# A change to a kernel

A Trainium2 kernel in raw Bass. Each change is traced through the code before it is run; then its result is given, and at the end why.

## The inputs

From the reference program:

~~~python
D_MODEL = 1024
BATCH = 1
SEQ = 256
DEPTH = 2
N_EVEN = (DEPTH + 1) // 2
N_ODD = DEPTH // 2
D_FF = 2816
N_MOD = 9
EPS = 1e-6
ATT_HEADS = 4
ATT_QK_DIM = 64
ATT_V_DIM = 2 * ATT_QK_DIM
QK_COLS = ATT_HEADS * 2 * ATT_QK_DIM
ATT_WIDTH = ATT_HEADS * ATT_V_DIM
Q_BLOCK = 128
POOL_WINDOWS = (2, 4, 8, 16)
POOL_GROUPS = len(POOL_WINDOWS)
POOL_WIDTH = D_MODEL // 2
POOL_GROUP_DIM = POOL_WIDTH // POOL_GROUPS
AB_IN_WIDTH = 2 * QK_COLS + ATT_WIDTH + POOL_WIDTH
MIX_WIDTH = ATT_WIDTH + POOL_WIDTH
CONV_WIDTH = D_MODEL
CONV_K = 3
DN_HEADS = 4
DN_HEAD_DIM = 128
DN_KEY_DIM = DN_HEADS * DN_HEAD_DIM
DN_VAL_DIM = DN_HEADS * DN_HEAD_DIM
DN_CONV = 4
DN_CHUNK = 64
CV_CHANNELS = 512
CV_KERNEL = 31
MLA_HEADS = 4
MLA_Q_LORA = 384
MLA_KV_LORA = 256
MLA_NOPE = 128
MLA_ROPE = 64
MLA_V = 128
ATTN_BLOCK = 128
ROPE_THETA = 10000.0
N_BRANCHES = 3
DEEPNORM_ALPHA = (2 * DEPTH) ** 0.25
DEEPNORM_BETA = (8 * DEPTH) ** -0.25
NORM_EPS = 1e-5
D_IN = sum(IN_SIZES)
def setup_inputs(seed=0):
    out = dict(first_inputs(seed))
    for name, value in second_inputs(seed + 1).items():
        if name != "x":
            out[name + "_2"] = value
    return out
def setup_inputs(seed=0):
    import zlib
    import numpy as np
    out = dict(_drawn_inputs(seed))
    spreads = {}
    factors = {'qk_norm_g': 3.956,
     'lambda_q1': 8.0,
     'lambda_q2': 2.885,
     'subln_g': 2.708,
     'b_gate_2': 8.0,
     'dn_a_log_2': 4.011,
     'dn_dt_bias_2': 3.927,
     'dn_norm_w_2': 8.0,
     'cv_glu_b_2': 8.0,
     'cv_dw_b_2': 8.0,
     'cv_ln_g_2': 8.0,
     'cv_ln_b_2': 8.0,
     'cv_b_pw2_2': 8.0,
     'mla_q_norm_w_2': 8.0,
     'mla_w_uq_2': 2.761,
     'mla_kv_norm_w_2': 8.0}
    for name, (base, spread) in spreads.items():
        noise = np.random.default_rng([zlib.crc32(name.encode()), seed]).standard_normal(out[name].shape)
        drawn = base * np.exp(spread * noise) if base else spread * noise
        out[name] = jnp.asarray(drawn.astype(out[name].dtype))
    for name, factor in factors.items():
        out[name] = (out[name] * factor).astype(out[name].dtype)
    return out
~~~

## The kernel

This version passes the check below. Parts that the changes do not touch are left out, as marked.

~~~python
import math
from contextlib import ExitStack
import concourse.bass as bass
from concourse import mybir
F32 = mybir.dt.float32
F32R = mybir.dt.float32r
BF16 = mybir.dt.bfloat16
I32 = mybir.dt.int32
ALU = mybir.AluOpType
ACT = mybir.ActivationFunctionType
AX = mybir.AxisListType.X
ds = bass.ds
P = 128
T = 256
TT = T // P
D = 1024
KT = D // P
DFF = 2816
PAIRS = DFF // 256
RING = 3
CH = 2048
HEADS = 4
QK_DIM = 64
A_EPS = 1e-6
# ... lines 25 to 41 left out
KR_AB = 72
# ... lines 43 to 47 left out
def block_kernel(nc, a, out):
    keep = ExitStack()
    with keep:
# ... lines 51 to 60 left out
        y_hi = sb("y_hi", [P, KT, T], F32R)
        y_lo = sb("y_lo", [P, KT, T], F32R)
        work = sb("work", [P, KT, T])
# ... lines 64 to 67 left out
        ident = sb("ident", [P, P])
# ... lines 69 to 73 left out
        ident_b = sb("ident_b", [P, P], BF16)
        cmask_b = sb("cmask_b", [P, P], BF16)
# ... lines 76 to 82 left out
        probs = sb("probs", [P, 2, 2, T])
        weights = sb("weights", [P, T])
        turned = sb("turned", [P, 2, P])
        sums = sb("sums", [P, 8, 2])
        negmax = sb("negmax", [P, 8, 2])
        recips = sb("recips", [P, 8, 2])
# ... lines 89 to 122 left out
        inv_count = carve(4, T)
        pool_w = carve(4, P)
# ... lines 125 to 127 left out
        a_cols = carve(85)
# ... lines 129 to 141 left out
        qk = carve(8, T)
        v_tok = carve(TT, 512)
# ... lines 144 to 184 left out
        par = flat(out_sb)
# ... lines 186 to 192 left out
        ps = keep.enter_context(nc.psum_tensor("ps", [P, 8, 512], F32))
# ... lines 194 to 236 left out
        evac = sem("evac")
        y_made = sem("y_made")
        y_hi_ready = sem("y_hi_ready")
# ... lines 240 to 242 left out
        at_probs = sem("at_probs")
        at_weights = sem("at_weights")
        at_turned = sem("at_turned")
        at_copied = sem("at_copied")
        at_out = sem("at_out")
        hd_sq = sem("hd_sq")
# ... lines 249 to 254 left out
        pooled = sem("pooled")
        pool_mm = sem("pool_mm")
# ... lines 257 to 339 left out
            return [j for j in range(width) if (m0 + j) % 3 == 2]
        def ordered_blocks(grp):
            return gate_blocks(grp) + col_blocks(grp)
        def gates_before(grp):
            return 2 * sum(len(gate_blocks(g)) for g in range(1, grp))
        def landing(grp, u):
            n = GROUPS[grp][2] + u
# ... lines 347 to 352 stand in the diff
            return 6 + 3 * l + j
        def at_half(c, t, half):
            return 4 * c + (2 * t + half + 1)
        def acc_count(c, t):
            return (0, 0, 2, 3, 5, 7, 8)[c] + (t + 1)
        def acc_count_b(l, j, t):
            return l * 5 + (10 + (0, 2, 3)[j] + t + 1)
# ... lines 360 to 374 left out
        def _(sp):
# ... lines 376 to 380 left out
            def load(src, kt, wait=True):
                s = slot_free(wait)
                n = src.shape[-1]
                dst = raw[s][:, 0:kt * n].rearrange("p (k n) -> p k n", k=kt)
                if kt > 1:
                    sp.dma_start(dst[:, kt // 2:kt, :], src[:, kt // 2:kt, :]).then_inc(landed[s], 16)
                    sp.dma_start(dst[:, 0:kt // 2, :], src[:, 0:kt // 2, :]).then_inc(landed[s], 16)
                else:
                    sp.dma_start(dst[:, :, 0:n // 2], src[:, :, 0:n // 2]).then_inc(landed[s], 16)
                    sp.dma_start(dst[:, :, n // 2:n], src[:, :, n // 2:n]).then_inc(landed[s], 16)
                at.n += 1
            def load_gu(wg, wu, start, half, wait=True):
                s = slot_free(wait)
                dst = raw[s][:].rearrange("p (k n) -> p k n", k=4)
                ks = slice(4 * half, 4 * half + 4)
                sp.dma_start(dst[:, :, 0:256], cols_of(wg, start)[:, ks, :]).then_inc(landed[s], 16)
                sp.dma_start(dst[:, :, 256:512], cols_of(wu, start)[:, ks, :]).then_inc(landed[s], 16)
# ... lines 398 to 411 left out
            def ffn_rest(wg, wu, wd, c, gains=None):
# ... lines 413 to 427 left out
                src = rows_of(wd, PAIRS - 1)
                dst = raw_d.rearrange("p (k n) -> p k n", k=2)
                sp.dma_start(dst[:, 0:1, :], src[:, 0:1, :]).then_inc(d_landed, 16)
                sp.dma_start(dst[:, 1:2, :], src[:, 1:2, :]).then_inc(d_landed, 16)
# ... lines 432 to 434 left out
            def ln_gains(l, j):
                for i, part in enumerate("gb"):
                    sp.dma_start(gain_shift[:, i, :], bc(a[f"ln{j + 1}_{part}_2"][ds(l, 1), :], (P, D)))\
# ... lines 438 to 447 left out
            def mix_a1():
                w = a["w_in_c"][0]
                for part in (1, 2, 0):
                    load(cols_of(w, part * D), KT)
                base = at.turns
                with sp.Fori(0, 3) as j:
                    at.turns = base + j
                    for part in (1, 2, 0):
                        load(cols_of(w, j * 256 + (part * D + 256)), KT)
# ... lines 457 to 461 left out
            def load_kr_ab(w):
                s = slot_free(True)
                dst = raw[s][:, 0:KT * KR_AB].rearrange("p (k n) -> p k n", k=KT)
                sp.dma_start(dst[:, :, 0:64], cols_of(w, C_KR, 64)).then_inc(landed[s], 16)
                sp.dma_start(dst[:, :, 64:KR_AB], cols_of(w, C_AB, 8)).then_inc(landed[s], 16)
# ... lines 467 to 475 left out
            for lo_, hi_, src in rows:
                sp.dma_start(a_rows[lo_:hi_, :], src).then_inc(params_in, 16)
# ... lines 478 to 525 left out
        def _(pool):
# ... lines 527 to 581 left out
            pool.dma_start(pool_w[:, :, :], a["pool_w"].rearrange("o g c d -> c (o g) d")).then_inc(params2_in, 16)
# ... lines 583 to 600 left out
            def windows():
                pool.wait_ge(evac, 8)
                for n, width in enumerate(WINDOWS):
                    half = width // 2
                    src = u_in if n == 0 else win[(n + 1) % 2]
                    dst = win[n % 2]
# ... lines 607 to 612 left out
                last.then_inc(pooled, 1)
# ... lines 614 to 708 left out
        def _(pe):
            at = Place()
            def take(j=0):
                pe.wait_ge(lo_ready, at.count(-j) + 1)
                return (at.n + j) % RING
            def used(last):
                last.then_inc(chunk_used, 1)
                at.n += 1
# ... lines 717 to 720 left out
            def cols_chunk(bank, vh, vl, kt=KT, n=256, waits=None, order=None, first=0):
# ... lines 722 to 725 left out
                for m in range(n // P):
                    dst = ps[:, bank + m // 2, T * (m % 2):T * (m % 2) + T]
# ... lines 728 to 765 left out
            def turn_hid(tiles):
                for t in tiles:
                    for k in range(2):
                        at_ = (2 * t + k) * P
                        last = pe.transpose(ps[:, 2, at_:at_ + P], hid[:, at_:at_ + P], ident[:])
# ... lines 771 to 786 left out
            def ffn(f, c, src, src_next, grp=None, params=None):
# ... lines 788 to 792 left out
                def pair(i, first=False, with_gates=False):
                    s = take()
# ... lines 795 to 797 left out
                    used(gate_up(s, 0, 1))
# ... lines 799 to 801 left out
                    s = take()
                    gate_up(s, 1, 0).then_inc(gu_ready, 1)
                    used(gate_up(s, 1, 1))
                    if with_gates:
                        gates(1)
                    s = take()
                    pe.wait_ge(hid_lo_ready, f * 12 + i)
                    down(*rows_in(s), 0, first)
                    used(down(*rows_in(s), 1, first))
                    if with_gates:
                        gates(2)
                s0 = take()
                x_ready(c, 0, 0)
                gate_up(s0, 0, 0)
                turn_x(c, 1, src)
                s1 = take(1)
# ... lines 818 to 820 left out
                used(gate_up(s0, 0, 1))
                x_ready(c, 1, 1)
                used(gate_up(s1, 1, 1))
# ... lines 824 to 835 left out
                sa = take()
# ... lines 837 to 840 left out
                sb_ = take(1)
# ... lines 842 to 845 left out
                sd = take(2)
# ... lines 847 to 850 left out
                used(gate_up(sa, 0, 1))
# ... lines 852 to 857 left out
                used(gate_up(sb_, 1, 1))
                used(down(*rows_in(sd), 1))
# ... lines 860 to 867 left out
            def mixer_start(c, src):
                repeat_last(20)
                turn_x(c, 1, src)
                repeat_last(22)
                x_ready(c, 1, 1)
            def out_rows(s, ks, t, first=False, final=False):
                xs = slice(t * P, t * P + P)
                return to_model(*rows_in(s, len(ks)), [y_hi[:, k, xs] for k in ks], [y_lo[:, k, xs] for k in ks],
                                t, first, final)
            def head_sums(tiles, src, bank, ready, value):
                pe.wait_ge(ready, value)
                for i in range(tiles):
                    for t in range(TT):
                        c = i * TT + t
                        last = pe.matmul(ps[:, bank, c:c + 1], src[:, i, t * P:t * P + P], ones[:, 0:1],
                                         start=True, stop=True)
                last.then_inc(hd_stats, 1)
            def head_rows(call, n, bank):
                pe.wait_ge(hd_diag, call + 1)
                for i in range(0, n, 4):
# ... lines 888 to 907 stand in the diff
                    pe.wait_ge(at_copied, item0 + (it + 1))
                    dst = ps[:, h // 2, T * (h % 2) + P * b:T * (h % 2) + P * b + P]
                    for kt in range(b + 1):
# ... lines 911 to 923 stand in the diff
            pe.transpose(ps[:, 0, 0:85], a_rows[:], ident[0:85, 0:85])
            pe.transpose(ps[:, 0, 128:200], b_rows[:, 0, :], ident[0:72, 0:72])
            pe.transpose(ps[:, 0, 256:328], b_rows[:, 1, :], ident[0:72, 0:72]).then_inc(rows_turned, 1)
            def first_sums(m, src, rhs, first=False):
                for t in range(KT):
                    last = pe.matmul(ps[:, 2, KT * m + t:KT * m + t + 1], src[:, t * P:t * P + P], rhs,
                                     start=(first and t == 0), stop=True, skip_group_check=True)
# ... lines 931 to 943 left out
            def mix_a0():
                for j in range(8):
                    bank = j % 3
                    if j >= 3:
                        pe.wait_ge(evac, j - 2)
                    if j in (4, 5):
                        s = take()
# ... lines 951 to 954 left out
                        for t in range(TT):
                            for i in range(4):
                                k = 4 * (j - 4) + i
                                xs = slice(t * P, t * P + P)
                                last = split_mm(ps[:, 1 + t, :], x_hi[:, k, xs], x_lo[:, k, xs], h[:, i, :],
                                                lw[:, i, :], k == 0, k == KT - 1)
                        used(last)
                    else:
                        cols_chunk(bank, x_hi, x_lo)
                    if j == 5:
                        pe.wait_ge(evac, 4)
                        for i in range(8):
                            for t in range(TT):
                                c = (i * TT + t) * 2
                                last = pe.matmul(ps[:, 4, c:c + 2], work[:, i, t * P:t * P + P], half_sel[:],
                                                 start=True, stop=True)
                        last.then_inc(hd_stats, 1)
                pe.wait_ge(hd_diag, 1)
                for i in range(16):
                    last = pe.matmul(ps[:, 4 + i // 4, (i % 4) * P:(i % 4) * P + P], bc_half[:, i, :], ident[:],
                                     start=True, stop=True)
# ... lines 976 to 1004 stand in the diff
                out_rows(s3, (2, 3), 0, final=True).then_inc(acc_ready, 1)
                used(out_rows(s1, (6, 7), 1))
                used(out_rows(s2, (0, 1), 1))
                turn_x(2, 0, xn)
                used(out_rows(s3, (2, 3), 1, final=True))
            def mix_a1():
                def turn(j, first):
                    if not first:
                        pe.wait_ge(c_copied, j)
                    cols_chunk(0, x_hi, x_lo)
                    if not first:
                        pe.wait_ge(cx_read, j)
                    cols_chunk(1, x_hi, x_lo)
                    if not first:
# ... lines 1019 to 1028 left out
                s0 = take()
                pe.wait_ge(y_lo_ready, 5)
                out_rows(s0, (0, 1), 0, first=True)
                used(out_rows(s0, (0, 1), 1, first=True))
                slots = [take(j) for j in range(2)]
                for j in range(2):
                    pe.wait_ge(y_lo_ready, 6 + j)
                    out_rows(slots[j], (2 * j + 2, 2 * j + 3), 0)
                slots.append(take(2))
                pe.wait_ge(y_lo_ready, 8)
                out_rows(slots[2], (6, 7), 0, final=True).then_inc(acc_ready, 1)
                for j in range(2):
                    used(out_rows(slots[j], (2 * j + 2, 2 * j + 3), 1))
                turn_x(5, 0, xn)
                used(out_rows(slots[2], (6, 7), 1, final=True))
# ... lines 1044 to 1053 left out
            def mix_b(l):
# ... lines 1055 to 1061 left out
                s = take()
# ... lines 1063 to 1067 left out
                used(last)
                proj(3)
                pe.wait_ge(kr_out, l + 1)
                for t in range(TT):
                    last = pe.transpose(ps[:, 3, T + KR_AB * t:T + KR_AB * t + KR_AB], kr_ab[:, t * P:t * P + P],
                                        ident[0:KR_AB, 0:KR_AB])
# ... lines 1074 to 1077 left out
                head_sums(8, work, 3, qkv_act, l * 6 + 4)
                for g in range(7, 9):
                    proj(g)
                head_rows(call_h(l, 0), 16, 4)
# ... lines 1082 to 1088 left out
                for i in range(8):
                    last = pe.matmul(ps[:, 6 + i // 4, (i % 4) * P:(i % 4) * P + P], diag[:, 8 + i, :], ident[:],
# ... lines 1091 to 1095 left out
                for c in range(2):
                    for h in range(HEADS):
                        kc = qkv[:, 4 + h, c * P:c * P + P]
                        pe.matmul(ps[:, 4 + c, h * P:h * P + P], kc, kc, start=True, stop=True)
                for c in range(2):
                    for h in range(HEADS):
# ... lines 1102 to 1108 left out
                for c in range(2):
                    for h in range(HEADS):
                        pe.transpose(ps[:, 4 + c, h * P:h * P + P], qkv[:, 4 + h, c * P:c * P + P], ident[:])
                for c in range(2):
                    for h in range(HEADS):
                        last = pe.transpose(ps[:, 6 + c, h * P:h * P + P], qkv[:, 8 + h, c * P:c * P + P], ident[:])
# ... lines 1115 to 1117 left out
                def half(h):
                    return [(i, slice((i % 4) * P, (i % 4) * P + P)) for i in range(4 * h, 4 * h + 4)]
                pe.wait_ge(e_first, l + 1)
                pe.wait_ge(evac, evac0 + 15)
                for h in range(2):
                    pe.matmul(ps[:, 2 + h, :], ident[:], emat[:, 4 * h:4 * h + 4, :], start=True, stop=True,
                              skip_group_check=True)
                pe.wait_ge(tok_done, l + 1)
                for h in range(2):
                    for i, cs in half(h):
                        last = pe.matmul(ps[:, 6 + h, cs], emat[:, i, :], ident[:], start=(i % 4 == 0), stop=True,
                                         skip_group_check=True)
                    last.then_inc(d_mm, 1)
                for s in range(1, LEVELS):
# ... lines 1132 to 1141 left out
                    if s + 1 < LEVELS:
                        for h in range(2):
                            parts_ready(h)
                            for i, cs in half(h):
                                last = pe.matmul(ps[:, 6 + h, cs], emat[:, i, :], tmat[:, i, :], start=False, stop=True,
                                                 skip_group_check=True)
                            last.then_inc(d_mm, 1)
                    for h in range(2):
                        if s + 1 == LEVELS:
                            parts_ready(h)
                        for i, cs in half(h):
                            last = pe.matmul(ps[:, 2 + h, cs], tmat[:, i, :], emat[:, i, :], start=False, stop=True,
                                             skip_group_check=True)
# ... lines 1155 to 1160 left out
                for h in range(HEADS):
# ... lines 1162 to 1166 left out
                for h in range(HEADS):
# ... lines 1168 to 1171 left out
                for h in range(HEADS):
# ... lines 1173 to 1175 left out
                for h in range(HEADS):
                    dst = ps[:, 6 + h // 2, T * (h % 2):T * (h % 2) + T]
                    pe.matmul(dst[:, 0:P], u_sb[:, h, :], qk_dec[:, h, :], start=True, stop=True)
                    pe.matmul(dst[:, P:T], s_state[:, h, :], q_dec[:, h, :], start=True, stop=False)
                    last = pe.matmul(dst[:, P:T], u_sb[:, 4 + h, :], qk_dec[:, 4 + h, :], start=False, stop=True)
                last.then_inc(o_mm, 1)
                proj(18)
                head_sums(4, work, 3, hd_sq, sq_at(l, 0))
                proj(19)
                head_rows(call_h(l, 1), 8, 4)
                proj(20)
                def branch(j, first):
                    for c in range(2):
                        cols_chunk(4 + 2 * c, y_hi, y_lo, kt=4, n=512, first=first,
# ... lines 1190 to 1194 left out
                pe.wait_ge(hd_sq, sq_at(l, 1))
                for i in range(4):
                    for t in range(TT):
                        pe.matmul(ps[:, 3, t:t + 1], work[:, 4 + i, t * P:t * P + P], ones[:, 0:1],
                                  start=(i == 0 and t == 0), stop=(i == 3), skip_group_check=True)
                        last = pe.matmul(ps[:, 3, 2 + t:3 + t], conv[:, i, t * P:t * P + P], ones[:, 0:1],
                                         start=False, stop=(i == 3), skip_group_check=True)
                last.then_inc(hd_stats, 1)
                proj(23)
                head_rows(call_h(l, 2), 4, 3)
# ... lines 1205 to 1207 left out
                pe.wait_ge(hd_sq, sq_at(l, 2))
                for i in range(5):
                    for t in range(TT):
                        c = t if i < 3 else 2 + t
                        last = pe.matmul(ps[:, 3, c:c + 1], work[:, i, t * P:t * P + P], ones[:, 0:1],
                                         start=(i == 0 and t == 0), stop=(i in (2, 4)), skip_group_check=True)
                last.then_inc(hd_stats, 1)
                proj(25)
                head_rows(call_h(l, 3), 4, 3)
# ... lines 1217 to 1220 left out
                for h in range(HEADS):
# ... lines 1222 to 1224 left out
                for h in range(HEADS):
# ... lines 1226 to 1234 left out
                for h in range(HEADS):
                    for k in range(2):
                        pe.matmul(ps[:, 6 + h // 2, T * (h % 2):T * (h % 2) + T], ukv[:, k, 256 * h:256 * h + P],
                                  low[:, 3 + k, :], start=(k == 0), stop=(k == 1))
                ukv_v = ukv[:].rearrange("p k (h n) -> p k h n", h=HEADS)
                pe.wait_ge(rope_done, l + 1)
                for t in range(TT):
                    for k in range(2):
                        last = pe.matmul(ps[:, 4 + t, :], low[:, 3 + k, t * P:t * P + P], ukv_v[:, k, :, P:2 * P],
                                         start=(k == 0), stop=(k == 1))
                last.then_inc(mla_mm, 1)
# ... lines 1246 to 1253 stand in the diff
                              skip_group_check=True)
                attention(l * 8 + 8, 1, score, v_mla)
                branch(2, 4)
                def y_pair(i):
                    pe.wait_ge(y_lo_ready, call_y(l, 6) + (i + 1))
                slots = [take(j) for j in range(2)]
                y_pair(0)
                for j in range(2):
                    out_rows(slots[j], (j,), 0, first=j == 0)
                slots.append(take(2))
                y_pair(1)
                out_rows(slots[2], (2, 3), 0)
                y_pair(2)
                for j in range(2):
                    used(out_rows(slots[j], (j,), 1, first=j == 0))
                slots.append(take(1))
                out_rows(slots[3], (4, 5), 0)
                slots.append(take(2))
                y_pair(3)
                out_rows(slots[4], (6, 7), 0, final=True).then_inc(acc_ready, 1)
                for j in (2, 3):
                    used(out_rows(slots[j], (2 * j - 2, 2 * j - 1), 1))
                turn_x(border_b(l, 1), 0, xt)
                used(out_rows(slots[4], (6, 7), 1, final=True))
            with pe.Fori(0, 2) as l:
                at.turns = l * LAYER_TURNS
                at.n = B0
                def turn_params():
                    pe.wait_ge(lay_rows, l * (11 * 16) + 11 * 16)
                    pe.transpose(ps[:, 3, 256:380], rows3[:], ident[0:124, 0:124])
                    pe.transpose(ps[:, 3, 0:58], rows1[:], ident[0:58, 0:58])
                    pe.transpose(ps[:, 3, 128:176], rows2[:], ident[0:48, 0:48]).then_inc(lay_turned, 1)
# ... lines 1286 to 1291 left out
        def _(act):
# ... lines 1293 to 1295 left out
            def convert():
# ... lines 1297 to 1300 left out
                f(w_hi[s][:, 0:n], raw[s][:, 0:n], ACT.Copy).then_inc(hi_ready, 1)
                at.n += 1
            def ahead(n):
                while at.n < min(n, limit[0]):
                    convert()
# ... lines 1306 to 1311 left out
            def normed(c, t):
                act.wait_ge(rstd_ready, 2 * c + t + 1)
                for half in range(2):
                    cols = slice(512 * half, 512 * half + 512)
                    f(xn[:, t, cols], xt[:, t, cols], ACT.Copy, scale=n_rstd[:, t:t + 1]).then_inc(h_ready, 1)
            def turned_x(t, half):
                return ps[:, 4 + 2 * t + half, :].rearrange("p (k n) -> p k n", k=4)
            def modulated(c, t):
                act.wait_ge(mod_ready, mod_group(c) + 1)
                for half in range(2):
                    act.wait_ge(xt_done, at_half(c, t, half))
                    for i in range(4):
                        k = 4 * half + i
                        last = f(x_fm[:, t, k, :], turned_x(t, half)[:, i, :], ACT.Identity,
                                 bias=mod[:, 3 * c, k:k + 1], scale=norm_col[:, c, k:k + 1])
                    last.then_inc(w_ready, 1)
            def rounded_x(c, t):
                for half in range(2):
                    act.wait_ge(xt_done, at_half(c, t, half))
                    f(x_hi[:, 4 * half:4 * half + 4, t * P:t * P + P], turned_x(t, half), ACT.Copy).then_inc(x_hi_ready, 1)
            def ffn(f_no, b, back, front=None, back_next=None):
# ... lines 1333 to 1338 left out
                def hid_rounded(count, tiles):
                    act.wait_ge(hid_turned, f_no * 12 + count)
                    t0, n = tiles[0], len(tiles)
                    f(hid_hi[:, t0:t0 + n, :, :], ps[:, 2, 2 * P * t0:2 * P * (t0 + n)]
                      .rearrange("p (t k n) -> p t k n", t=n, k=2), ACT.Copy).then_inc(hid_hi_ready, 1)
# ... lines 1344 to 1362 left out
                f(d_hi, raw_d, ACT.Copy).then_inc(d_hi_ready, 1)
# ... lines 1364 to 1379 left out
                    front[0](1)
                    front[1](1)
            act.wait_ge(cols_ready, 1)
            f(c_act[:], a_cols[:, 77:85], ACT.Silu).then_inc(c_ready, 1)
            def exps(it, item0, heads, scale):
                act.wait_ge(at_max, item0 + (it + 1))
                if it >= 2:
# ... lines 1387 to 1406 stand in the diff
            def y_round(count0, made, src, pair):
                act.wait_ge(y_made, made)
                f(y_hi[:, 2 * pair:2 * pair + 2, :], src[:, 2 * pair:2 * pair + 2, :], ACT.Copy)\
                    .then_inc(y_hi_ready, 1)
            def mix_a0(b):
                for j in range(8):
                    ahead(b + j + 3)
                    chunk_done(b + j)
                    src = ps[:, j % 3, :].rearrange("p (k n) -> p k n", k=2)
                    if j < 4:
                        f(qk[:, 2 * j:2 * j + 2, :], src, ACT.Copy)
                        f(work[:, 2 * j:2 * j + 2, :], src, ACT.Square).then_inc(evac, 1)
                    elif j == 5:
                        f(v_tok[:, 0, :], ps[:, 1, :], ACT.Copy).then_inc(evac, 1)
                        f(v_tok[:, 1, :], ps[:, 2, :], ACT.Copy).then_inc(evac, 1)
# ... lines 1422 to 1438 stand in the diff
                for j in range(4):
                    n = b + 3 * j
                    chunk_done(n)
                    if j:
                        act.wait_ge(cx_read, j)
                    f(c_sb[:], ps[:, 0, :].rearrange("p (k n) -> p k n", k=2), ACT.Copy).then_inc(c_copied, 1)
                    ahead(n + 6)
                    y_round(4, 2 + j + 1, work, j)
                    if j == 2:
                        act.wait_ge(rope_conv, 1)
                        f(sin_t[:], angle, ACT.Sin)
                        f(cos_t[:], angle, ACT.Sin, scale=0.5).then_inc(rope_sin, 1)
# ... lines 1451 to 1476 left out
            f(lam[:, 1:3], ps[:, 2, 400:402], ACT.Exp).then_inc(lam_exp, 1)
# ... lines 1478 to 1488 left out
            def mix_b(l):
                n0 = B_MIX
                def bank(g):
# ... lines 1492 to 1495 left out
                def act_qkv(g):
# ... lines 1497 to 1499 left out
                    if g < 4:
                        act.drain()
                        last = f(work[:, 2 * g:2 * g + 2, :], pair, ACT.Square)
                    last.then_inc(qkv_act, 1)
                def gate_out(g):
# ... lines 1505 to 1508 left out
                    for i in range(2):
                        m = 2 * j + i
                        last = f(gate[:, m, :], bank(g)[:, T * i:T * i + T], ACT.Sigmoid,
                                 bias=cols1[:, CB_GATE + 8 * br + m:CB_GATE + 8 * br + m + 1])
                    last.then_inc(evac, 1)
                for g in range(6):
# ... lines 1515 to 1517 left out
                    f(stage[:], bank(g), ACT.Copy)
                    for i in range(2):
                        t = 2 * g + i
                        last = f(qkv[:, t, :], bank(g)[:, T * i:T * i + T], ACT.Copy, scale=cols2[:, 36 + t:37 + t])
                    last.then_inc(evac, 1)
                    act_qkv(g)
                    if g == 2:
                        ahead(n0 + 6)
                        chunk_done(n0 + 3)
                        f(k_rope[:], ps[0:64, 3, 0:T], ACT.Copy)
                        f(kr_ab, ps[0:KR_AB, 3, 0:T], ACT.Copy).then_inc(kr_out, 1)
                    if g == 3:
                        act.wait_ge(ab_mm, l + 1)
                        f(ab[:], ps[:, 3, T:T + TT * KR_AB].rearrange("p (t n) -> p t n", t=TT)[:, :, 64:KR_AB], ACT.Copy)\
                            .then_inc(ab_copied, 1)
                    if g == 4:
                        act.wait_ge(ab_in, l + 1)
                        f(gl[:, 2, :], gl[:, 1, :], ACT.Exp)
                        f(gl[:, 3, :].rearrange("p (t h) -> p t h", t=TT), ab[:, :, 4:8], ACT.Exp, scale=-1.0)
                        f(gl[:, 4, 0:4], head_par[:, 0, :], ACT.Exp).then_inc(ab_exp, 1)
                for g in (6, 7):
                    arrived(g)
                    f(z_act[:, 2 * (g - 6):2 * (g - 6) + 2, :], bank(g).rearrange("p (k n) -> p k n", k=2), ACT.Silu)\
                        .then_inc(evac, 1)
                for g in range(8, 12):
# ... lines 1543 to 1547 left out
                    for i in range(2):
                        t = 2 * p + i
                        c = CB_GLU + 4 * gated + t
                        last = f(sig[:, i, :] if gated else glu[:, t, :], bank(g)[:, T * i:T * i + T],
# ... lines 1552 to 1554 left out
                f(emat[:], emat[:], ACT.Exp)
                f(gl[:, 8, 0:4], gcol[:, 4:8], ACT.Exp)
                f(gl[:, 8, 4:8], gl[:, 11, 0:4], ACT.Exp)
                f(q_dec[:], ps[:, 5, :].rearrange("p (h n) -> p h n", h=HEADS), ACT.Exp)
                f(tmat[:], ps[:, 6:8, :].rearrange("p b (h n) -> p (b h) n", n=P), ACT.Copy, scale=-1.0)\
                    .then_inc(dec_exp, 1)
                def low_out(g):
                    arrived(g)
                    f(low[:, g - 12, :], bank(g)[:, 0:T], ACT.Copy).then_inc(evac, 1)
# ... lines 1564 to 1578 left out
                f(wt[:], ps[:, 6, :].rearrange("p (h n) -> p h n", n=P), ACT.Copy).then_inc(u_copied, 1)
# ... lines 1580 to 1582 left out
                f(work[:, 0:4, :], two_banks(6), ACT.Square).then_inc(hd_sq, 1)
# ... lines 1584 to 1592 left out
                f(work[:, 4:8, :], conv[:], ACT.Square).then_inc(hd_sq, 1)
                gate_out(22)
                ahead(n0 + 29)
                for i in range(2):
# ... lines 1597 to 1601 left out
                    f(y_hi[:, 4 + 2 * i:6 + 2 * i, :], work[:, 4 + 2 * i:6 + 2 * i, :], ACT.Copy).then_inc(y_hi_ready, 1)
# ... lines 1603 to 1605 left out
                f(work[:, 0:5, :], low[:], ACT.Square).then_inc(hd_sq, 1)
# ... lines 1607 to 1610 left out
                f(q_rope[:], ps[0:64, 6:8, :].rearrange("p b (k n) -> p (b k) n", k=2), ACT.Copy).then_inc(mla_sb, 1)
# ... lines 1612 to 1614 left out
                f(v_mla[:], ps[:, 4:6, :], ACT.Copy).then_inc(mla_sb, 1)
                gate_out(28)
                attention(l * 8 + 8, 1, 192 ** -0.5)
                for i in range(2):
                    src = ps[:, i, :].rearrange("p (k n) -> p k n", k=2)
                    f(work[:, 4 + 2 * i:6 + 2 * i, :], src, ACT.Copy)
                    f(y_hi[:, 4 + 2 * i:6 + 2 * i, :], src, ACT.Copy).then_inc(y_hi_ready, 1)
# ... lines 1622 to 1644 left out
        def _(dve):
# ... lines 1646 to 1654 left out
            def ahead(n):
                while at.n < min(n, limit[0]):
                    convert()
# ... lines 1658 to 1738 left out
            def ada_summed(grp, i):
                last = v.tensor_reduce(ada_red[:, i, :], turn_row(grp).rearrange("p (c n) -> p c n", n=32), AX, ALU.add)
# ... lines 1741 to 1757 left out
            def gate_rest(grp, n):
                j = gate_blocks(grp)[n // 2]
                g = (GROUPS[grp][0] + j) // 3
                cols = slice(512 * (n % 2), 512 * (n % 2) + 512)
# ... lines 1762 to 1765 left out
            def mod_finish(grp):
# ... lines 1767 to 1770 left out
                for i in range(0, len(blocks), 2):
                    m, two = m0 + blocks[i], min(2, len(blocks) - i)
                    for q in range(4):
                        qs = slice(32 * q, 32 * q + 32)
                        v.tensor_tensor(mod[qs, m:m + two, :], got[qs, i:i + two, :, q], bias[qs, m:m + two, :], ALU.add)
                dve.drain()
                for j in blocks:
                    n = (m0 + j) // 3
                    if (m0 + j) % 3 == 1:
                        v.scalar_tensor_tensor(out=norm_col[:, n, :], in0=mod[:, m0 + j, :], scalar=1.0,
                                               in1=a_cols[:, 8 * n:8 * n + 8], op0=ALU.add, op1=ALU.mult)
                dve.drain().then_inc(mod_ready, 1)
            def ffn(f_no, b, back, border, grp=None, params=None):
                def made(i, t):
                    dve.wait_ge(gate_read, f_no * (2 * PAIRS) + (i * 2 + (t + 1)))
                    ts = slice(t * T, t * T + T)
# ... lines 1787 to 1828 left out
                else:
# ... lines 1830 to 1833 left out
                    for i in range(1, n):
                        count = (total - late) * i // (n - 1) - (total - late) * (i - 1) // (n - 1)
                        pair(i, tuple((count + part) // 4 for part in (3, 1, 2, 0)), gates if i == n - 1 else 0)
# ... lines 1837 to 1847 left out
                made(n, 0)
                hid_rest(n + 1, (0,))
                if params:
                    params()
                if grp is not None and col_blocks(grp):
                    mod_finish(grp)
                border(lambda: made(n, 1), lambda: hid_rest(n + 2, (1,)), b + FFN_CH)
# ... lines 1855 to 1863 stand in the diff
                def weight(it):
                    n = P * (it // HEADS + 1)
                    par = it % 2
                    dve.wait_ge(at_probs, item0 + (it + 1))
                    v.reciprocal(recips[:, it, 0:heads], sums[:, it, 0:heads])
                    dve.drain()
                    if it >= 1:
                        dve.wait_ge(at_turned, item0 + it)
                    if heads == 1:
                        v.tensor_scalar(weights[:, 0:n], probs[:, par, 0, 0:n], recips[:, it, 0:1], None, ALU.mult)\
                            .then_inc(at_weights, 1)
                        return
                    v.tensor_scalar(weights[:, 0:n], probs[:, par, 1, 0:n], recips[:, it, 1:2], lam[:, 0:1],
                                    ALU.mult, ALU.mult)
# ... lines 1878 to 1888 stand in the diff
                lo_of(y_lo[:, sl, :], whole[:, sl, :], y_hi[:, sl, :]).then_inc(y_lo_ready, 1)
            def head_scales(call, bank, n, inv, eps, meanwhile=None):
                dve.wait_ge(hd_stats, call + 1)
                v.tensor_scalar(moment[:, 0:n], ps[:, bank, 0:n], inv, eps, ALU.mult, ALU.add).then_inc(hd_moment, 1)
                if meanwhile:
                    meanwhile()
                dve.wait_ge(hd_rstd, call + 1)
# ... lines 1896 to 1899 left out
            v.tensor_copy(a_cols[:], ps[:, 0, 0:85])
# ... lines 1901 to 1903 left out
            def late_constants():
                dve.wait_ge(const_ready, 2)
                v.tensor_copy(ident_b[:], ident[:])
                v.tensor_copy(cmask_b[:], cmask)
# ... lines 1908 to 1911 left out
                for n, width in enumerate(WINDOWS):
                    v.tensor_scalar(inv_count[:, n, :], win[1][:, 0, :], 1.0 / width, None, ALU.max)
# ... lines 1914 to 1933 left out
            v.scalar_tensor_tensor(out=norm_col[:, 0, :], in0=mod[:, 1, :], scalar=1.0, in1=a_cols[:, 0:8],
# ... lines 1935 to 1941 left out
            v.tensor_scalar(sub_gain[:], a_cols[:, 48:49], 1.0 - LAM_INIT, None, ALU.mult)
# ... lines 1943 to 1982 left out
            def mix_a0(b):
                for j in range(8):
                    ahead(b + j + 3)
                    if j == 5:
                        head_scales(0, 4, 32, 1.0 / QK_DIM, A_EPS)
# ... lines 1988 to 1991 left out
                dve.drain()
                v.tensor_scalar(lam[:, 0:1], lam[:, 3:4], -LAM_INIT, None, ALU.add)
                dve.wait_ge(hd_rows, 1)
                for i in range(4):
                    last = v.scalar_tensor_tensor(
                        out=qk[:, 2 * i:2 * i + 2, :], in0=qk[:, 2 * i:2 * i + 2, :], scalar=qk_gain[:, i // 2:i // 2 + 1],
                        in1=ps[:, 4 + i, :].rearrange("p (k n) -> p k n", k=2), op0=ALU.mult, op1=ALU.mult)
# ... lines 1999 to 2013 stand in the diff
            def rope_angles():
                dve.wait_ge(rope_pow, 1)
                dve.wait_ge(rope_in, 16)
                v.tensor_copy(angle, pos_i)
                dve.drain()
                v.tensor_scalar(angle, angle, inv_freq[:, 2:3], None, ALU.mult)
                dve.drain()
# ... lines 2021 to 2026 left out
                for part in (part1, part2, two_pi - part1 - part2):
                    dve.drain()
                    v.scalar_tensor_tensor(out=angle, in0=turns_f, scalar=-part, in1=angle, op0=ALU.mult, op1=ALU.add)
# ... lines 2030 to 2036 left out
            def mix_a1(b):
                for j in range(4):
# ... lines 2039 to 2045 left out
                    for tap in range(3):
                        for i in range(2):
                            t = 2 * j + i
                            col = a_cols[:, 53 + 8 * tap + t:54 + 8 * tap + t]
                            if tap == 0:
                                v.tensor_scalar(work[:, t, :], vpad[:, i, 0:T], col, None, ALU.mult)
                            else:
                                v.scalar_tensor_tensor(out=work[:, t, :], in0=vpad[:, i, tap:T + tap], scalar=col,
                                                       in1=work[:, t, :], op0=ALU.mult, op1=ALU.add)
# ... lines 2055 to 2058 left out
                    v.tensor_tensor(work[:, 2 * j:2 * j + 2, :], work[:, 2 * j:2 * j + 2, :],
# ... lines 2060 to 2062 left out
                    y_rest(4 + j + 1, work, j)
# ... lines 2064 to 2079 left out
            def mix_b(l):
# ... lines 2081 to 2199 left out
                v.tensor_tensor(emat[:], bmat[:], bc(ident[:].unsqueeze(1), (P, 8, P)), ALU.add).then_inc(e_first, 1)
# ... lines 2201 to 2204 left out
                for c in range(2):
                    col = gl[:, 8, 4:8] if c == 0 else gl[:, 7, 0:4]
# ... lines 2207 to 2242 left out
                for i in range(2):
# ... lines 2244 to 2248 left out
                    v.tensor_tensor(work[:, sl, :], work[:, sl, :], z_act[:, sl, :], ALU.mult).then_inc(y_made, 1)
# ... lines 2250 to 2388 left out
~~~

## The check

Each version is built for the chip and then run in the instruction-level simulator with its race detector on. The run must end, and the outputs must be finite and agree with the reference within bounds. A version can fail by a data race, a semaphore race, a deadlock, NaN or inf, wrong values, a read of memory that it has not written, or a refusal by the build. The simulator fills memory that was never written with NaN and refuses most reads of bytes that still belong to an earlier tile.

## Change 1, to the kernel above

~~~diff
--- before.py
+++ after.py
@@ -347,6 +347,10 @@
             return n % LANDINGS, n // LANDINGS + 1
         def turn_row(grp):
             return gate_row[:, (2, 2, 1, 2)[grp], :]
+        def score_at(it):
+            return ps[:, 4 + it % 3, :].rearrange("p (j n) -> p j n", n=T)
+        def turned_at(it):
+            return ps[:, 2, T * (it % 2):T * (it % 2) + T].rearrange("p (k n) -> p k n", n=P)
         def border_b(l, j):
             return 7 + 3 * l + j
         def call_n(l, j):
@@ -888,20 +892,20 @@
                     w = min(4, n - i)
                     last = pe.matmul(ps[:, bank + i // 4, 0:w * P], ones[:], diag[:, i:i + w, :], start=True, stop=True)
                 last.then_inc(hd_rows, 1)
-            def attention(item0, heads, score, v_tiles):
+            def attention(item0, heads, score, v_tiles, between=None):
                 def scores(it):
-                    if it >= 2:
-                        pe.wait_ge(at_probs, item0 + (it - 1))
+                    if it >= 3:
+                        pe.wait_ge(at_probs, item0 + (it - 2))
                     b = it // HEADS
-                    score(it % HEADS, b, 4 + 2 * (it % 2))
                     for j in range(heads):
-                        last = pe.matmul(ps[:, 4 + 2 * (it % 2) + j, P * b:P * b + P], ident_b[:], cmask_b[:],
+                        score(it % HEADS, j, b, score_at(it)[:, j, 0:P * (b + 1)])
+                        last = pe.matmul(score_at(it)[:, j, P * b:P * b + P], ident_b[:], cmask_b[:],
                                          start=False, stop=True, skip_group_check=True)
                     last.then_inc(at_scores, 1)
                 def turn(it):
                     pe.wait_ge(at_weights, item0 + (it + 1))
                     for kt in range(it // HEADS + 1):
-                        last = pe.transpose(ps[:, 2 + it % 2, kt * P:kt * P + P], weights[:, kt * P:kt * P + P], ident[:])
+                        last = pe.transpose(turned_at(it)[:, kt, :], weights[:, kt * P:kt * P + P], ident[:])
                     last.then_inc(at_turned, 1)
                 def values(it):
                     h, b = it % HEADS, it // HEADS
@@ -911,13 +915,15 @@
                         last = pe.matmul(dst, v_tiles[:, kt, h * P:h * P + P], turned[:, kt, :],
                                          start=(kt == 0), stop=(kt == b))
                     last.then_inc(at_out, 1)
-                scores(0)
-                scores(1)
+                for it in range(3):
+                    scores(it)
                 for it in range(8):
                     turn(it)
-                    if it + 2 < 8:
-                        scores(it + 2)
+                    if it + 3 < 8:
+                        scores(it + 3)
                     values(it)
+                    if between:
+                        between(it)
             pe.wait_ge(const_ready, 1)
             pe.wait_ge(const_dve, 1)
             pe.wait_ge(params_in, 6 * 16)
@@ -976,29 +982,29 @@
                 last.then_inc(hd_rows, 1)
                 pe.wait_ge(hd_scaled, 1)
                 pe.wait_ge(evac, 8)
-                def score(h, b, bank):
-                    for j in range(2):
-                        part = slice(64 * j, 64 * j + 64)
-                        pe.matmul(ps[:, bank + j, 0:P * (b + 1)], qk[part, h, P * b:P * b + P],
-                                         qk[part, 4 + h, 0:P * (b + 1)], start=True, stop=False,
-                                         skip_group_check=True)
-                attention(0, 2, score, v_tok)
-                pe.wait_ge(pooled, 1)
-                for i in range(4):
-                    last = pe.matmul(ps[:, 2 + i // 2, T * (i % 2):T * (i % 2) + T], pool_w[:, i, :], inv_count[:, i, :],
-                                     start=True, stop=True)
-                last.then_inc(pool_mm, 1)
-                head_sums(4, work, 4, hd_sq, 1)
-                head_rows(1, 8, 6)
+                def score(h, j, b, dst):
+                    part = slice(64 * j, 64 * j + 64)
+                    pe.matmul(dst, qk[part, h, P * b:P * b + P], qk[part, 4 + h, 0:P * (b + 1)], start=True, stop=False,
+                              skip_group_check=True)
+                def between(it):
+                    if it == 5:
+                        pe.wait_ge(pooled, 1)
+                        for i in range(4):
+                            last = pe.matmul(ps[:, 3 + 4 * (i // 2), T * (i % 2):T * (i % 2) + T], pool_w[:, i, :],
+                                             inv_count[:, i, :], start=True, stop=True)
+                        last.then_inc(pool_mm, 1)
+                attention(0, 2, score, v_tok, between)
                 s0 = take()
                 pe.wait_ge(y_lo_ready, 1)
                 out_rows(s0, (4, 5), 0, first=True)
+                head_sums(4, work, 0, hd_sq, 1)
                 s1 = take(1)
                 pe.wait_ge(y_lo_ready, 2)
                 out_rows(s1, (6, 7), 0)
+                used(out_rows(s0, (4, 5), 1, first=True))
+                head_rows(1, 8, 0)
+                s2 = take(1)
                 pe.wait_ge(y_lo_ready, 3)
-                used(out_rows(s0, (4, 5), 1, first=True))
-                s2 = take(1)
                 out_rows(s2, (0, 1), 0)
                 s3 = take(2)
                 pe.wait_ge(y_lo_ready, 4)
@@ -1246,8 +1252,7 @@
                 proj(28)
                 pe.wait_ge(mla_sb, l * 2 + 2)
                 pe.wait_ge(evac, evac0 + 29)
-                def score(h, b, bank):
-                    dst = ps[:, bank, 0:P * (b + 1)]
+                def score(h, j, b, dst):
                     pe.matmul(dst, q_nope[:, h, P * b:P * b + P], k_nope[:, h, 0:P * (b + 1)], start=True, stop=False,
                               skip_group_check=True)
                     pe.matmul(dst, q_rope[:, h, P * b:P * b + P], k_rope[:, 0:P * (b + 1)], start=False, stop=False,
@@ -1387,20 +1392,22 @@
                     act.wait_ge(at_weights, item0 + (it - 1))
                 n = P * (it // HEADS + 1)
                 for j in range(heads):
-                    last = f(probs[:, it % 2, j, 0:n], ps[:, 4 + 2 * (it % 2) + j, 0:n], ACT.Exp,
+                    last = f(probs[:, it % 2, j, 0:n], score_at(it)[:, j, 0:n], ACT.Exp,
                              bias=negmax[:, it, j:j + 1], scale=scale, accum_out=sums[:, it, j:j + 1])
                 last.then_inc(at_probs, 1)
-            def attention(item0, heads, scale):
+            def attention(item0, heads, scale, between=None):
                 exps(0, item0, heads, scale)
+                exps(1, item0, heads, scale)
                 for it in range(8):
-                    if it < 7:
-                        exps(it + 1, item0, heads, scale)
                     act.wait_ge(at_turned, item0 + (it + 1))
                     if it >= 1:
                         act.wait_ge(at_out, item0 + it)
                     n = it // HEADS + 1
-                    f(turned[:, 0:n, :], ps[:, 2 + it % 2, 0:n * P].rearrange("p (k n) -> p k n", k=n),
-                      ACT.Copy).then_inc(at_copied, 1)
+                    f(turned[:, 0:n, :], turned_at(it)[:, 0:n, :], ACT.Copy).then_inc(at_copied, 1)
+                    if it + 2 < 8:
+                        exps(it + 2, item0, heads, scale)
+                    if between:
+                        between(it)
                 act.wait_ge(at_out, item0 + 8)
             def two_banks(b):
                 return ps[:, b:b + 2, :].rearrange("p b (k n) -> p (b k) n", k=2)
@@ -1422,17 +1429,22 @@
                     elif j > 5:
                         f(u_in[:, 2 * (j - 6):2 * (j - 6) + 2, :], src, ACT.Copy).then_inc(evac, 1)
                 ahead(b + 11)
-                attention(0, 2, QK_DIM ** -0.5)
+                def pool_out(i):
+                    act.wait_ge(pool_mm, 1)
+                    src = ps[:, 3 + 4 * (i // 2), T * (i % 2):T * (i % 2) + T]
+                    col = a_cols[:, 49 + i:50 + i]
+                    f(work[:, 4 + i, :], src, ACT.Copy, scale=col)
+                    return f(y_hi[:, 4 + i, :], src, ACT.Copy, scale=col)
+                def between(it):
+                    if it == 6:
+                        pool_out(0)
+                        pool_out(1).then_inc(y_hi_ready, 1)
+                attention(0, 2, QK_DIM ** -0.5, between)
                 f(out_sb[:], two_banks(0), ACT.Copy)
                 f(work[:, 0:4, :], two_banks(0), ACT.Square).then_inc(hd_sq, 1)
-                act.wait_ge(pool_mm, 1)
-                for i in range(4):
-                    src = ps[:, 2 + i // 2, T * (i % 2):T * (i % 2) + T]
-                    col = a_cols[:, 49 + i:50 + i]
-                    f(work[:, 4 + i, :], src, ACT.Copy, scale=col)
-                    last = f(y_hi[:, 4 + i, :], src, ACT.Copy, scale=col)
-                    if i % 2:
-                        last.then_inc(y_hi_ready, 1)
+                pool_out(2)
+                pool_out(3).then_inc(y_hi_ready, 1)
+                ahead(b + 12)
                 for i in range(2):
                     y_round(0, i + 1, work, i)
             def mix_a1(b):
@@ -1855,9 +1867,8 @@
             def attention(item0, heads, scale):
                 def largest(it):
                     n = P * (it // HEADS + 1)
-                    par = it % 2
                     dve.wait_ge(at_scores, item0 + (it + 1))
-                    v.tensor_reduce(recips[:, it, 0:heads], ps[:, 4 + 2 * par:4 + 2 * par + heads, 0:n], AX, ALU.max)
+                    v.tensor_reduce(recips[:, it, 0:heads], score_at(it)[:, 0:heads, 0:n], AX, ALU.max)
                     dve.drain()
                     v.tensor_scalar(negmax[:, it, 0:heads], recips[:, it, 0:heads], -scale, None, ALU.mult)\
                         .then_inc(at_max, 1)
@@ -1878,11 +1889,12 @@
                     dve.drain()
                     v.scalar_tensor_tensor(out=weights[:, 0:n], in0=probs[:, par, 0, 0:n], scalar=recips[:, it, 0:1],
                                            in1=weights[:, 0:n], op0=ALU.mult, op1=ALU.add).then_inc(at_weights, 1)
-                largest(0)
+                for it in range(3):
+                    largest(it)
                 for it in range(8):
-                    if it < 7:
-                        largest(it + 1)
                     weight(it)
+                    if it + 3 < 8:
+                        largest(it + 3)
             def y_rest(count, whole, pair):
                 dve.wait_ge(y_hi_ready, count)
                 sl = slice(2 * pair, 2 * pair + 2)
@@ -1999,15 +2011,15 @@
                 last.then_inc(hd_scaled, 1)
                 ahead(b + 11)
                 attention(0, 2, QK_DIM ** -0.5)
-                head_scales(1, 4, 8, 1.0 / P, A_EPS)
+                y_rest(1, work, 2)
+                head_scales(1, 0, 8, 1.0 / P, A_EPS, lambda: y_rest(2, work, 3))
                 make_diag(8, hd_diag)
-                for i in range(2):
-                    y_rest(i + 1, work, 2 + i)
+                ahead(b + 12)
                 dve.wait_ge(hd_rows, 2)
                 for i in range(2):
                     v.scalar_tensor_tensor(
                         out=work[:, 2 * i:2 * i + 2, :], in0=out_sb[:, 2 * i:2 * i + 2, :], scalar=sub_gain[:, 0:1],
-                        in1=ps[:, 6 + i, :].rearrange("p (k n) -> p k n", k=2), op0=ALU.mult, op1=ALU.mult)\
+                        in1=ps[:, i, :].rearrange("p (k n) -> p k n", k=2), op0=ALU.mult, op1=ALU.mult)\
                         .then_inc(y_made, 1)
                 for i in range(2):
                     y_rest(i + 3, work, i)
~~~

### Trace

**1. The hunks in order.**
- Helpers: `score_at(it)` is bank 4+it%3 split into two 256-column halves. `turned_at(it)` is bank 2, half it%2.
- PE `attention`: scores run three ahead, the mask follows each head, and `at_probs` is waited at it-2. Turns go to bank 2, and there is a `between` hook.
- PE `mix_a0`: the pool matmuls move into `between(5)`, banks 3 and 7. `head_sums` goes to bank 0, `head_rows` to banks 0 and 1, and `out_rows` is reordered.
- PE `mix_b`: `score` takes a destination.
- ACT `exps` and `attention`: new banks, exps two ahead, and a hook.
- ACT `mix_a0`: `pool_out(0)` and `pool_out(1)` at it=6, 2 and 3 after attention, and `ahead(b + 12)`.
- DVE: three `largest` first; `y_rest` 1 and 2 earlier; statistics from bank 0, rows from banks 0 and 1; `ahead(b + 12)`.

**2. Score banks.** Items 0 to 7 use banks 4,5,6,4,5,6,4,5. `scores(3)` waits `at_probs` 1, so exps(0) has read bank 4. exps(0) itself waited `at_max` 1, so largest(0) had read it too. `scores(5)` waits 3 and `scores(7)` waits 5, which is exps(4), the previous owner of bank 5. The distance of three matches the modulus. ACT and DVE never share a bank: exps(k) follows largest(k), and largest(k+3) needs scores(k+3), which needs exps(k).

**3. Two heads in one bank.** Does the second start=True spoil the first head? The PE order is score j=0 (start), mask j=0 (accumulate), score j=1 (start), mask j=1. The Trainium skill's PSUM page says `first_mm` clears bits over the whole bank but leaves data. Head 0 already has its mask when head 1 clears, so nothing later adds to it. Had all scores preceded all masks, head 0's mask would have overwritten its scores. The interleaving is what saves it.

**4. Row tiles.** Head 0 uses rows 0:64 and head 1 rows 64:128, now in one bank, and different row tiles must not write one bank at once. Between them stands `ident_b[:]` against `cmask_b[:]`, a 128-row matmul that occupies both row groups. So the two half-row matmuls are not neighbours. The next item's head 0 goes to another bank.

**5. Turned halves.** Could PE transpose item 1 into bank 2 while ACT copies item 0 from it? PE runs turn(0), scores(3), values(0), turn(1). values(0) waits `at_copied` 1, so the copy is over. The last trip is the same: turn(7) follows values(6), which waited `at_copied` 7. `turned` is guarded by `at_out` item0+it.

**6. Progress of the three queues.** First trips:
- DVE does largest 0, 1, 2, which need only scores 0 to 2.
- ACT does exps 0 and 1.
- weight(0) needs `at_probs` 1, and turn(0) needs `at_weights` 1.
- PE scores(3) needs `at_probs` 1.
- ACT copy(0) needs `at_turned` 1, then exps(2) needs `at_max` 3 (done) and `at_weights` 1 (done).
- weight(1) needs `at_probs` 2 and `at_turned` 1, and largest(4) needs scores(4), which needs `at_probs` 2.

Middle trip, it=4: ACT exps(6) needs `at_max` 7 from largest(6), which follows weight(3) and scores(6); scores(6) needs `at_probs` 4. All of these are met. Last trip: weight(7) needs exps(7), issued after copy(5). No cycle appears. The two `probs` halves hold: exps(k) waits `at_weights` k-1, that is weight(k-2).

**7. Pool matmuls at it=5.** PE waits `pooled` 1. The printed part of `windows` waits only `evac` 8, and its middle is left out. Bank 7 is outside 4 to 6; its earlier reader is the qk scaling, closed by `hd_scaled`. No printed line in attention uses bank 3 now; whether an older reader in left-out lines remains is not visible. ACT reads bank 3 at it=6 after `pool_mm`, while PE writes banks 2 and 1. `work[:, 4:8]` held squares, read by PE before `hd_stats`, long finished.

**8. The reordered tail and banks 4 to 7.** Where does `out_rows` accumulate? `to_model` is left out. `turn_x(2, 0, xn)` fills banks 4 and 5 between the t=0 finish and the t=1 finish, which suggests t=0 in 4 and 5, t=1 in 6 and 7. For t=0, score readers are done, since turn(7) followed weight(7), which followed exps(7). For t=1, `used(out_rows(s0, (4, 5), 1, first=True))` now comes earlier and would write bank 7, which ACT `pool_out(2)` and `pool_out(3)` read. PE has waited `y_lo_ready` 2 by then. That comes from y_rest(2), which waited `y_hi_ready` 2, raised by the last instruction of `pool_out(3)`. The read is over.

**9. Bank 0 reuse.** `head_sums` writes bank 0 after `hd_sq` 1. ACT's copy to `out_sb` and its Square both read banks 0 and 1, and only the Square increments. The PSUM page describes the ScalarE queue as strict FIFO, so the copy precedes the Square. `head_rows` writes banks 0 and 1 after `hd_diag` 2, which follows the DVE moment read. DVE then reads `ps[:, i, :]`, i=0,1, after `hd_rows` 2. PE touches neither bank in the remaining `out_rows` if step 8's layout holds, and PE waits `y_lo_ready` 4, which follows both DVE reads.

**10. Tail waits.** DVE y_rest(1) needs `y_hi_ready` 1, raised at ACT it=6. PE then does out_rows(s0) and head_sums, giving `hd_stats` 2. DVE raises `hd_moment`, runs y_rest(2), and waits `hd_rstd`, whose producer is left out and does not appear in the printed ACT body. Could `ahead(b + 12)` hang? Chunk b+11 shares a ring slot with b+8, freed by `used` of s0, which needs only y_lo 2. Both engines reach it without needing b+11. `s3 = take(2)` needs `lo_ready` b+12, supplied by DVE before its `hd_rows` wait. `y_hi_ready` still counts 1,2 for the pool and 3,4 for `y_round`.

**11. `mix_b`.** Bank 5 is new for scores. It held V, copied to `v_mla` under `mla_sb` l*2+2, and PE waits for that. Bank 6 was already a score bank. `branch(2, 4)` follows values(7), so every score read is over. With heads=1 the reduce operand is [P,1,n] to [P,1], legal. Shapes of `turned_at(it)[:, 0:n, :]` and `turned[:, 0:n, :]` agree.

**12. Weighing.** No printed line gives a fault. The riskiest new access is the earlier t=1 `out_rows` into the bank of `pool_out(2)` and `pool_out(3)`, closed by `pe.wait_ge(y_lo_ready, 2)`. The residual risk lies in unseen users of bank 3 and in the unseen conversion code after `ahead(b + 12)`. The forecast is that the version passes.

Verdict before the run: it passes the check (chance of passing: 84 in 100).

### Result

The version failed with a data race.

~~~text
PsumBankConflict: PSUM bank conflict (core 0): PE WRITE(ps) and the earlier PE WRITE(ps) both use PSUM bank 4, partitions 0-31, and nothing orders them: the earlier instruction is PE instruction #1368 and engine PE is only synchronized with PE instructions through #1367. PSUM collision: two Tensor Engine matmuls from different row tiles (stationary operands at SBUF partitions 0 and 64, tiling mode 64x128) write the same PSUM bank quadrant (partitions 0-127 and 0-127) without ordering. The PE array runs different row tiles of one tiling mode concurrently; on trn2 this is NRT error 1004 (PSUM_COLLISION) at 4 or more fp32 columns per matmul and silently wrong sums at 1-2 columns.
Prior Instruction I-3012 :  PE Matmult wait:S[evac]>=8 out=[dt.float32@ps_set+2048:[[4096, 128], [1, 128]]] in=[dt.float32@mix_mem_set+1024:[[12288, 64], [1, 128]], dt.float32@mix_mem_set:[[12288, 64], [1, 128]]] start_tensor_calc=True stop_tensor_calc=False tile_size=(64, 128) tile_position=(0, 0) 
Current Instruction I-3014 :  PE Matmult out=[dt.float32@ps_set+2304:[[4096, 128], [1, 128]]] in=[dt.float32@mix_mem_set+787456:[[12288, 64], [1, 128]], dt.float32@mix_mem_set+786432:[[12288, 64], [1, 128]]] start_tensor_calc=True stop_tensor_calc=False tile_size=(64, 128) tile_position=(64, 0) 
~~~

## Trying a fix

Both writers are PE matmuls in item 0's `scores`. I-3012 (tile_position (0, 0)) writes at ps+2048 = 4 * 512, the start of bank 4; I-3014 (tile_position (64, 0)) writes at 2304 = 2048 + 256, head 1's half of that bank. The diff's `score_at` puts both heads in one bank, where they had separate ones. Step 4 took the full-row mask between them for an ordering; the message says PE is ordered only through #1367, one short of #1368. Separate banks for three items would need six, and banks 4 to 6 plus the pool's 3 and 7 make five. So a repair must make head 1 wait for head 0's completion. A semaphore on head 0's mask supplies that. `mix_b` has one head per item and no such pair.

~~~diff
--- before.py
+++ after.py
@@ -246,4 +246,5 @@
         at_copied = sem("at_copied")
         at_out = sem("at_out")
+        at_head = sem("at_head")
         hd_sq = sem("hd_sq")
         hd_stats = sem("hd_stats")
@@ -899,7 +900,11 @@
                     b = it // HEADS
                     for j in range(heads):
+                        if j:
+                            pe.wait_ge(at_head, item0 + (it + 1))
                         score(it % HEADS, j, b, score_at(it)[:, j, 0:P * (b + 1)])
                         last = pe.matmul(score_at(it)[:, j, P * b:P * b + P], ident_b[:], cmask_b[:],
                                          start=False, stop=True, skip_group_check=True)
+                        if j + 1 < heads:
+                            last.then_inc(at_head, 1)
                     last.then_inc(at_scores, 1)
                 def turn(it):
~~~

Head 0's mask raises `at_head` on completion, and head 1's score waits for count it+1, so the two row tiles are ordered for all eight items. The next increment follows that wait in PE order, so the count cannot race, and the awaited mask is already issued, so nothing can hang. With one head the semaphore is untouched. The main risk is a second fault hidden behind this one, in left-out users of bank 3 or in the reordered tail. Chance of passing: 80 in 100.

The patched version passed the check.

The run confirms that ordering head 0's mask before head 1's score clears the report and hides no second fault; the patched version was not run on a chip. It cures the fault and keeps scores three ahead, giving up any overlap of the two heads' matmuls in an item. "So a repair must make head 1 wait" is too strong: two items in flight, with banks per head, need four. No other printed place needs it.

## Why change 1 failed

The rule is in the message and in the Trainium skill's PSUM page: different row tiles of one tiling mode must not write one bank × quadrant unordered, although one queue issues them. `part = slice(64 * j, 64 * j + 64)` makes the heads different row tiles, and `score_at(it)[:, j, ...]` gives both one bank.

Between them PE issued only the mask matmul `ident_b[:], cmask_b[:]`, with no wait, and the checker does not take that as ordering. Before the change `bank + j` gave each head its own bank, and within one item a bank received only one row tile's scores.

The collision is real on trn2 for concurrent tiles. Whether a chip overlaps these two across a full-array matmul was not run, and the simulator's report does not settle it.

The trace in hindsight. Step 4 had the right question and closed it wrongly. It said that the mask matmul "occupies both row groups. So the two half-row matmuls are not neighbours." That assumed that a full-height matmul in between orders the two row tiles, and the check did not accept it as an ordering.

The printed code was enough: `part` gives partitions 0 and 64, `score_at` gives one bank, and no `wait_ge` stood between j = 0 and j = 1. The removed `bank + j` showed the separation being lost. The patched version puts a wait there.

Step 3 is sound on the written-bits. Step 12's "No printed line gives a fault" falls with step 4, and it ranked the later `out_rows` write above this one.

To carry over. When a change packs matmul outputs into fewer PSUM banks, list the start partition of each stationary operand: two different row tiles of one tiling mode in one bank × quadrant need a real wait or an explicit drain between them, and a full-array matmul issued in between did not count as one here.
